# A change to a kernel

A Trainium2 kernel in raw Bass. Each change is traced through the code before it is run; then its result is given, and at the end why.

## The inputs

From the reference program:

~~~python
D_MODEL = 1024
BATCH = 1
SEQ = 256
DEPTH = 1
GRID_W = 64
CTX_LEN = 256
NORM_EPS = 1e-6
N_MOD = 6
NA_HEADS = 16
NA_HEAD_DIM = 64
NA_WIDTH = NA_HEADS * NA_HEAD_DIM
NA_KH = 8
NA_KW = 16
ROPE_BASE = 10000.0
SSD_WIDTH = 2 * D_MODEL
SSD_HEAD_DIM = 64
SSD_HEADS = SSD_WIDTH // SSD_HEAD_DIM
SSD_GROUPS = 4
SSD_STATE = 128
SSD_CONV = 5
SSD_CHUNK = 128
SSD_XBC = SSD_WIDTH + 2 * SSD_GROUPS * SSD_STATE
N_EXPERTS = 16
EXPERT_FF = 2048
EC_CAPACITY_FACTOR = 2
IN_COLS = 3 * NA_WIDTH + SSD_WIDTH + SSD_XBC + 2 * SSD_HEADS + 2 * D_MODEL
DEPTH_2 = 2
HEAD_DIM = 64
A_HEADS = 4
A_VDIM = 2 * HEAD_DIM
B_HEADS = 8
B_BRANCHES = ((128, 1), (512, 4), (2048, 16))
B_BLOCK = 128
C_HEADS = 16
C_Q_RANK = 384
C_KV_RANK = 256
C_NOPE = 64
C_ROPE = 32
C_VDIM = 64
C_SCALE = (C_NOPE + C_ROPE) ** -0.5
IDX_HEADS = 8
IDX_DIM = 64
IDX_ROPE = 32
TOPK_MAX = 256
Q_BLOCK = 128
D_FF = 4 * D_MODEL
PLE_DIM = 256
ROPE_THETA = 10000.0
EPS = 1e-6
N_EVEN = (DEPTH_2 + 1) // 2
F32 = jnp.float32
def setup_inputs(seed=0):
    out = dict(first_inputs(seed))
    for name, value in second_inputs(seed + 1).items():
        if name != "x":
            out[name + "_2"] = value
    return out
def setup_inputs(seed=0):
    import zlib
    import numpy as np
    out = dict(_drawn_inputs(seed))
    spreads = {}
    factors = {'norm_post_ffn': 3.268,
     'na_rpb': 7.136,
     'ssd_d_skip': 4.442,
     'g_cq_2': 2.743,
     'g_ckv_2': 5.435}
    for name, (base, spread) in spreads.items():
        noise = np.random.default_rng([zlib.crc32(name.encode()), seed]).standard_normal(out[name].shape)
        drawn = base * np.exp(spread * noise) if base else spread * noise
        out[name] = jnp.asarray(drawn.astype(out[name].dtype))
    for name, factor in factors.items():
        out[name] = (out[name] * factor).astype(out[name].dtype)
    return out
~~~

## The kernel

This version passes the check below. Parts that the changes do not touch are left out, as marked.

~~~python
from contextlib import ExitStack
import numpy as np
import concourse.bass as bass
from concourse import mybir
F32 = mybir.dt.float32
F32R = mybir.dt.float32r
ALU = mybir.AluOpType
ACT = mybir.ActivationFunctionType
AX = mybir.AxisListType
P = 128
L = 256
TT = L // P
D = 1024
KT = D // P
# ... lines 15 to 17 left out
SLOTS = 4
# ... lines 19 to 21 left out
SSD_W, SSD_HEADS, SSD_G, SSD_N, CONV = 2048, 32, 4, 128, 5
GB = SSD_W // SSD_G // P
GH = SSD_HEADS // SSD_G
NE, FF, CAP = 16, 2048, 32
A_HEADS, B_HEADS = 4, 8
C_HEADS, CQ, CKV, CROPE, CNOPE = 16, 384, 256, 32, 64
# ... lines 28 to 34 left out
LAM_INIT = 0.2
# ... lines 36 to 47 left out
def constants():
# ... lines 49 to 80 left out
    tab = np.stack([na[0] * s, na[1] * s, na[0], na[1], ab[0] * s, ab[1] * s, ab[0], ab[1],
# ... lines 82 to 97 left out
def layouts(v):
# ... lines 99 to 110 left out
    pc = [col(a["b_ada"][0])] + [col(a["norm_" + n][0]) for n in ("pre_mix", "post_mix", "pre_ffn", "post_ffn")]
# ... lines 112 to 163 left out
def build(nc, d, out):
    es = ExitStack()
    with es:
# ... lines 167 to 175 left out
        work = sb("work", [P, WORK])
# ... lines 177 to 183 left out
        tab = late[:, 3 * D:4 * D].rearrange("p (i l) -> p i l", l=L)
# ... lines 185 to 195 left out
        lam = sb("lam", [P, 8])
        sT = sb("sT", [P, KT, 32 + 2 * (ADA_SET - 1)])
        small = sb("small", [P, 64])
        epsc = sb("epsc", [P, 1])
        bank = [es.enter_context(nc.psum_tensor(f"bank{i}", [P, 512], F32)) for i in range(8)]
# ... lines 201 to 204 left out
        def tb(name):
            return (tab_na if name.startswith("na") else tab)[:, TAB.index(name) % 4, :]
        def pc(name, i, n=1):
            return pcol[:, PCOL[name] + i:PCOL[name] + i + n]
        ident, ones = cm("ident"), cm("ones")
# ... lines 210 to 223 left out
        tables_in = sem("tables_in")
        N_TABLES = 5
        x_in = sem("x_in")
        slot_full = [sem(f"slot_full{i}") for i in range(SLOTS)]
        chunk_used = sem("chunk_used")
        stage_end = sem("stage_end")
        gemm_ready, gemm_freed = sem("gemm_ready"), sem("gemm_freed")
        rows_ready = sem("rows_ready")
        dve_step, act_step, pool_step = sem("dve_step"), sem("act_step"), sem("pool_step")
# ... lines 233 to 237 left out
        sq_done, std_done, xn_done, tr_ready = (sem(n) for n in ("sq_done", "std_done", "xn_done", "tr_ready"))
        post_squared, post_gained, post_std, x_done, norm_std, norm_done, turn_ready, hn_made = (sem(n) for n in (
# ... lines 240 to 246 left out
        def stepper(eng, s):
            def link(ins):
                counts[id(s)] = counts.get(id(s), 0) + 1
                ins.then_inc(s, 1)
                eng.wait_ge(s, counts[id(s)])
            return link
# ... lines 253 to 262 left out
        GROUP, groups = {}, 0
        for name, n in ([(f"{t}{h}", 4) for h in (0, 1) for t in "qkv"] + [("dt", 1)]
                        + [(f"{t}{g}", n) for g in range(SSD_G) for t, n in (("xs", 4), ("bc", 2), ("z", 4))]
                        + [("gates", 16), ("na", 8), ("ssd", 8)]
                        + [("aq", 4), ("ak", 4), ("av", 2), ("bq", 4), ("bk", 4), ("bv", 2), ("up0", 32), ("ple0", 4)]
# ... lines 268 to 270 left out
        CHUNK, chunks, NAME_OF = {}, [], {}
        used = [0]
        SPLIT = []
        def chunk(name, src, kt, n, released=None, split=False):
            if released is None:
                used[0] += 1
                released = (chunk_used, used[0])
            CHUNK[name] = len(chunks)
            NAME_OF[len(chunks)] = name
            chunks.append((src, kt, n, released))
            if split:
                assert kt * n <= SLOT // 2
                SPLIT.append(name)
        def ada_chunk(i):
            chunk(f"ada{i}", d["w_ada"][0, i], KT, 512, (ada_ready, i + 1))
        for i in range(ADA_FIRST):
# ... lines 287 to 293 stand in the diff
        def narrow_chunk(name, src, n, group_end):
            chunk(name, src, KT, n, (gemm_ready, group_end), True)
        for h in (0, 1):
            for i, t in enumerate("qkv"):
                if t == "v":
# ... lines 299 to 311 left out
        for u in range(4):
            for k in range(2):
                chunk(f"ssd_{u}{k}", d["w_ssd"][k, u], KT, 256, (gemm_ready, GROUP["ssd"] + 2 * u + 2) if k else None, True)
        ROWS = {}
        nrows = [0]
        def rows_chunks(name, w, split=False):
            ROWS[name] = nrows[0]
            nrows[0] += 4
            for h in range(2):
                for u in range(1 + split):
                    n = D // (1 + split)
                    chunk(f"{name}{h}{u}", w[u, h], n // P, 512,
                          (rows_ready, ROWS[name] + 3 + h), split)
        rows_chunks("out", d["w_out"], True)
        FIRST_EXPERT, EXPERT_KEPT = len(chunks), 8
# ... lines 327 to 368 left out
        def slot(name):
            c = CHUNK[name]
            _, kt, n, _ = chunks[c]
            return ring[:, c % SLOTS, 0:kt * n].rearrange("p (t n) -> p t n", t=kt)
        hi_made, lo_made = sem("hi_made"), sem("lo_made")
        def halves_of(name, memory):
            c = CHUNK[name]
            _, kt, n, _ = chunks[c]
            return [memory[:, c % SLOTS, i * SLOT // 2:i * SLOT // 2 + kt * n] for i in range(2)]
        def split_upper(act, name):
            c = CHUNK[name]
            act.wait_ge(slot_full[c % SLOTS], slot_count(c))
            act.copy(halves_of(name, ring_parts)[1], halves_of(name, ring)[0]).then_inc(hi_made, 1)
        def split_lower(dve, name):
            lo, hi = halves_of(name, ring_parts)
            dve.wait_ge(hi_made, SPLIT.index(name) + 1)
            dve.tensor_tensor(lo, halves_of(name, ring)[0], hi, ALU.subtract).then_inc(lo_made, 1)
        PIECE = 512
        def split_lower_pool(pool, name):
            lo, hi = halves_of(name, ring_parts)
            whole = halves_of(name, ring)[0]
            _, kt, n, _ = chunks[CHUNK[name]]
            pool.wait_ge(hi_made, SPLIT.index(name) + 1)
            for c in range(0, kt * n, PIECE):
                ins = pool.tensor_tensor(lo[:, c:c + PIECE], whole[:, c:c + PIECE], hi[:, c:c + PIECE], ALU.subtract)
            ins.then_inc(lo_made, 1)
# ... lines 395 to 398 left out
        def split_chunk(pe, name):
            _, kt, n, _ = chunks[CHUNK[name]]
            pe.wait_ge(lo_made, SPLIT.index(name) + 1)
            lo, hi = (x.rearrange("p (t n) -> p t n", t=kt) for x in halves_of(name, ring_parts))
# ... lines 403 to 409 left out
        def wait_chunk(pe, name):
            c = CHUNK[name]
            pe.wait_ge(slot_full[c % SLOTS], slot_count(c))
        def feat_groups(pe, name, blocks, rows, t0, t1, first, n_groups, ready=None):
            for i in range(n_groups):
                n, block = first + i, blocks + i
                w = split_chunk(pe, name if name in CHUNK else f"{name}_{block // 2}")
                c = block % 2 * P
                if n >= 4:
                    pe.wait_ge(gemm_freed, n - 3)
                for k in range(KT):
                    if ready is not None and i == 0:
                        ready(pe, k)
                    last = product3(pe, bank[n % 4][:, 0:t1 - t0], [x[:, k, c:c + P] for x in w], [x[:, k, t0:t1] for x in rows],
                                    k == 0, k == KT - 1)
                last.then_inc(gemm_ready, 1)
# ... lines 426 to 487 left out
        MERGE, EXPERTS, ATTENTION, MLP, PLE, LATENT = range(6)
        POSTED, NORMED, SCALED = [0, 1, 2, 3, 5, 6], [0, 1, 4], [2, 5]
        x_halves = [[xres[:, t, 512 * h:512 * h + 512] for h in range(2)] for t in range(TT)]
        hn = work[:, 0:KT * L].rearrange("p (k l) -> p k l", k=KT)
        xnm = work[:, KT * L:KT * L + TT * D].rearrange("p (t n) -> p t n", t=TT)
        AFTER_N = KT * L + TT * D
        hn_parts = parts_in_work("hn_parts", [P, 2, AFTER_N // L, L], 0)
        hn_hi, hn_lo = (hn_parts[:, i, 0:KT, :] for i in range(2))
        def root_of_rows(act, halves, junk, c, done, squared=None, first=0, scale=1.0, between=None):
            link = stepper(act, act_step)
            for h, (ready, n, src) in enumerate(halves):
                if h and between is not None:
                    between()
                act.wait_ge(ready, n)
                square = act.activation(junk[h], src, ACT.Square, scale=scale, accum_out=small[:, c + h:c + h + 1])
                if squared is None:
                    link(square)
                else:
                    square.then_inc(squared, 1)
                    act.wait_ge(squared, first + h + 1)
# ... lines 508 to 516 stand in the diff
            dve.wait_ge(x_done, 4 * end + 2 * t + 2)
            dve.wait_ge(norm_std, 2 * NORMED.index(end) + t + 1)
            link(dve.reciprocal(small[:, c:c + 1], small[:, c - 1:c]))
            for h in range(2):
                dve.tensor_scalar(xnm[:, t, 512 * h:512 * h + 512], x_halves[t][h], small[:, c:c + 1], None, ALU.mult).then_inc(norm_done, 1)
        def turn_bank(end, t, j):
            if end in (PLE, PLE + 3):
# ... lines 524 to 529 stand in the diff
                if k % 4 == 0:
                    wait_turned(pe, end, 3 + k // 4)
            return ready
        def wait_turned(pe, end, n):
# ... lines 534 to 540 stand in the diff
                    pe.wait_ge(x_done, 4 * end + 2 * t + j + 1)
                    src = xres[:, t, :]
                for k in range(4):
                    last = pe.transpose(turn_bank(end, t, j)[:, k * P:(k + 1) * P], src[:, (4 * j + k) * P:(4 * j + k + 1) * P], ident)
                last.then_inc(turn_ready, 1)
        def turned_tile(dve, end, t, mul=None, parts=False, lower=None):
            link = stepper(dve, dve_step)
            lower = hn_lo if lower is None else lower
            for j in range(2):
                dve.wait_ge(turn_ready, 4 * end + 2 * t + j + 1)
                dst = hn[:, 4 * j:4 * j + 4, t * P:(t + 1) * P]
                src = turn_bank(end, t, j)[:, :].rearrange("p (k q) -> p k q", k=4)
                if mul is None and parts:
                    hi, lo = (x[:, 4 * j:4 * j + 4, t * P:(t + 1) * P] for x in (hn_hi, gate_lo))
                    link(dve.tensor_copy(hi, src))
                    dve.tensor_tensor(lo, src, hi, ALU.subtract).then_inc(hn_made, 1)
                    continue
                if mul is None:
                    dve.tensor_copy(dst, src).then_inc(hn_made, 1)
                    continue
                m = mul[:, 4 * j:4 * j + 4].unsqueeze(2).broadcast_to([P, 4, P])
                if not parts:
                    dve.tensor_tensor(dst, src, m, ALU.mult).then_inc(hn_made, 1)
                    continue
                if end in SCALED and t == 0:
                    dve.wait_ge(upper_made, 2 * KT + 2 * SCALED.index(end) + j + 1)
                else:
                    link(dve.tensor_tensor(hn_hi[:, 4 * j:4 * j + 4, t * P:(t + 1) * P], src, m, ALU.mult))
                for k in range(4):
                    i = 4 * j + k
                    ins = dve.scalar_tensor_tensor(lower[:, i, t * P:(t + 1) * P], src[:, k, :], mul[:, i:i + 1],
                                                   hn_hi[:, i, t * P:(t + 1) * P], ALU.mult, ALU.subtract)
                ins.then_inc(hn_made, 1)
# ... lines 574 to 576 left out
        def post_act(act, end, ready, counts_of, junk, t, between=None):
            scale = 1.0
            if end - 1 in SCALED:
                act.wait_ge(std_done, FIRST_ROOTS + SCALED.index(end - 1) + 1)
                scale = inverse_square(t)
# ... lines 582 to 584 left out
        def square_of_half(act, end, i, junk):
            t, h = i // 2, i % 2
            act.wait_ge(x_done, 4 * end + i + 1)
            act.activation(junk, x_halves[t][h], ACT.Square, accum_out=small[:, 48 + i:49 + i]).then_inc(sq_done, 1)
        def inverse_squares(dve, end):
# ... lines 590 to 595 left out
            dve.reciprocal(small[:, INVERSE:INVERSE + 2], small[:, 54:56]).then_inc(std_done, 1)
# ... lines 597 to 604 left out
        def round_tile(act, end, t, mul):
            for j in range(2):
                act.wait_ge(turn_ready, 4 * end + 2 * t + j + 1)
# ... lines 608 to 616 left out
        def gained(dve, end, tmp, t, h):
            dve.wait_ge(post_squared, 4 * POSTED.index(end) + 2 * t + h + 1)
            dst, src, gains = tmp[:, 2 * t + h, :], bank[4 + 2 * t + h][:, :], grow[:, 512 * h:512 * h + 512]
            if end - 1 in SCALED:
                dve.scalar_tensor_tensor(dst, src, inverse_square(t), gains, ALU.mult, ALU.mult).then_inc(post_gained, 1)
            else:
                dve.tensor_tensor(dst, src, gains, ALU.mult).then_inc(post_gained, 1)
        def residual(dve, end, tmp, t):
            link = stepper(dve, dve_step)
            c = 36 + 8 * t
            dve.wait_ge(post_std, 2 * POSTED.index(end) + t + 1)
            link(dve.reciprocal(small[:, c:c + 1], small[:, c - 1:c]))
            dve.wait_ge(post_gained, 4 * POSTED.index(end) + 2 * t + 2)
            for h in range(2):
                x = x_halves[t][h]
                dve.scalar_tensor_tensor(x, tmp[:, 2 * t + h, :], small[:, c:c + 1], x, ALU.mult, ALU.add).then_inc(x_done, 1)
        def close_dve(dve, end, tmp, mul=None, parts=False, together=False, before_last=None):
            for h in range(2):
                gained(dve, end, tmp, 0, h)
            residual(dve, end, tmp, 0)
            if end in NORMED and not together:
                norm_dve(dve, end, 0)
            gained(dve, end, tmp, 1, 0)
            if not together:
                turned_tile(dve, end, 0, mul, parts)
            gained(dve, end, tmp, 1, 1)
            residual(dve, end, tmp, 1)
            if together:
                norm_dve(dve, end, 0)
                norm_dve(dve, end, 1)
                turned_tile(dve, end, 0, mul, parts)
            elif end in NORMED:
                norm_dve(dve, end, 1)
            if before_last is not None:
                before_last(dve)
            turned_tile(dve, end, 1, mul, parts)
# ... lines 653 to 669 left out
        x_taken, ctx_taken, x_made, ctx_made = sem("x_taken"), sem("ctx_taken"), sem("x_made"), sem("ctx_made")
        mul1_ready, first_halves = sem("mul1_ready"), sem("first_halves")
        def first_root(act, i):
            act.wait_ge(sq_done, 2 * i + 2)
            act.activation(small[:, 8 + 2 * i:10 + 2 * i], small[:, 2 * i:2 * i + 2], ACT.Sqrt, bias=epsc[:, :], scale=1.0 / D).then_inc(std_done, 1)
        def first_norm(dve, i, src, xn):
# ... lines 676 to 678 left out
            for t in range(TT):
                dve.tensor_scalar(xn[:, t, :], src[:, t, :], small[:, 16 + 2 * i + t:17 + 2 * i + t], None, ALU.mult).then_inc(xn_done, 1)
        def turn_rows(pe, xn, g, b):
# ... lines 682 to 685 left out
            last.then_inc(tr_ready, 1)
# ... lines 687 to 697 left out
        def ada_act(act):
# ... lines 699 to 707 left out
            hi, whole = halves_of("q0_0", ring_parts)[1], halves_of("q0_0", ring)[0]
# ... lines 709 to 727 left out
        def ada_pool(pool):
            lo, hi = halves_of("q0_0", ring_parts)
            whole = halves_of("q0_0", ring)[0]
            pool.wait_ge(hi_made, 1)
            for c in range(1024, 2048, PIECE):
                ins = pool.tensor_tensor(lo[:, c:c + PIECE], whole[:, c:c + PIECE], hi[:, c:c + PIECE], ALU.subtract)
# ... lines 734 to 768 left out
        def ada_dve(dve):
# ... lines 770 to 782 left out
            lo, hi = halves_of("q0_0", ring_parts)
# ... lines 784 to 845 left out
        def rope_act(act, group, extra=None):
# ... lines 847 to 856 left out
        def rope_pe(pe, group, swap):
            n = rope_n["pe"]
            rope_n["pe"] += 1
            pe.wait_ge(gemm_freed, group + 1)
            if n >= 2:
                pe.wait_ge(swap_freed, n if 8 <= n < 16 else n - 1)
            pe.matmul(swap_bank(n)[:, 0:L], cm(swap), raw[:, n % 2, :], start=True, stop=True).then_inc(swap_ready, 1)
        def roped_groups(pe, name, rows, t1, swap, between, ready=None, extra={}):
            n = GROUP[name]
            for b in range(4):
                feat_groups(pe, name, b, rows, 0, t1, n + b, 1, ready if b == 0 else None)
                if b:
                    rope_pe(pe, n + b - 1, swap)
                if b in extra:
                    extra[b](pe)
            between()
            rope_pe(pe, n + 3, swap)
        def rope_dve(dve, cos, sin, outs):
            link = stepper(dve, dve_step)
            n = rope_n["dve"]
            rope_n["dve"] += 1
            dve.wait_ge(swap_ready, n + 1)
            if n:
                dve.wait_ge(rope_done, n)
            link(dve.tensor_tensor(rp[:, 0, :], raw[:, n % 2, :], cos, ALU.mult))
            dve.tensor_tensor(rp[:, 1, :], swap_bank(n)[:, 0:L], sin, ALU.mult).then_inc(swap_freed, 1)
            dve.wait_ge(swap_freed, n + 1)
            for i, (dst, p0, p1) in enumerate(outs):
                ins = dve.tensor_tensor(dst, rp[p0:p1, 0, :], rp[p0:p1, 1, :], ALU.add)
                if i < len(outs) - 1:
                    link(ins)
            ins.then_inc(rope_done, 1)
# ... lines 889 to 894 left out
        class Attention:
# ... lines 896 to 907 left out
            together = 2
# ... lines 909 to 932 left out
        def att_dve(dve, A, after, lam_of=None, between={}):
# ... lines 934 to 997 left out
        def head_values(A, v, PT, heads, causal, first, store, banks=(4, 5)):
# ... lines 999 to 1013 left out
            def after(dve, u):
# ... lines 1015 to 1056 left out
        def first_queries(pe):
# ... lines 1058 to 1061 left out
            def parts(name):
                lo, hi = (v.rearrange("p (t n) -> p t n", t=KT) for v in halves_of(name, ring_parts))
                return hi, lo
            hi, lo = parts("q0_0")
# ... lines 1066 to 1082 left out
            hi, lo = parts("q0_1")
# ... lines 1084 to 1332 left out
        sp = work[:, dt_at:dt_at + 6 * 256].rearrange("p (i t h) -> p i t h", i=6, t=4)
# ... lines 1334 to 1744 left out
        def ssd_dve(dve):
# ... lines 1746 to 1750 left out
            def convolve(g, b):
# ... lines 1752 to 1758 left out
                for k in range(1, CONV):
                    ins = dve.scalar_tensor_tensor(c, x[:, :, k:k + L], pc("conv_w", m * CONV + k), c, ALU.mult, ALU.add)
# ... lines 1761 to 1779 left out
            def weight(g, i):
# ... lines 1781 to 1789 left out
                for dr in range(2):
                    h = slice(32 * dr + GH * g, 32 * dr + GH * g + GH)
                    if i < 2:
                        ins = dve.tensor_tensor(per_head(xdt[:, dr, i, :]), src, spread(dtv[:, i, h]), ALU.mult)
                        if dr == 0:
                            link(ins)
                    else:
                        ins = dve.tensor_tensor(per_head(xw[:, dr, i - 2, :]), src, spread(wctx[:, i - 2, h]), ALU.mult)
                        ins.then_inc(xw_done, 1)
                if i >= 2:
                    dve.wait_ge(xw_done, 4 * g + 2 * (i - 1))
                    ins = dve.drain()
# ... lines 1802 to 1814 left out
            def add_carried(g):
                for dr in range(2):
                    for t in range(TT):
# ... lines 1818 to 1820 left out
                        ins = dve.tensor_tensor(yoff[:, t, :], yoff[:, t, :], yo2, ALU.add)
# ... lines 1822 to 1983 left out
        tmp5 = work[:, r5.at:r5.at + 4 * 512].rearrange("p (j n) -> p j n", j=4)
# ... lines 1985 to 2061 left out
        def gather(pe, half, first, last):
            experts = slice(HALF * half, HALF * half + HALF)
            for k in range(first, last):
# ... lines 2065 to 2067 left out
                for t in range(TT):
# ... lines 2069 to 2072 left out
                    done = pe.matmul(b, xn_lo[:, t, k * P:(k + 1) * P], pick5[:, t, experts], start=False, stop=t == TT - 1)
# ... lines 2074 to 2151 left out
        FE = FIRST_EXPERT
# ... lines 2153 to 2305 left out
        tab_in, pT_in = sem("tab_in"), sem("pT_in")
# ... lines 2307 to 2327 left out
        def ple_piece(pe, l, i, k):
# ... lines 2329 to 2334 left out
            ins = pe.matmul(ple_bank(l, i)[:, :], pT[:, k, t * P:(t + 1) * P], xnm[:, k, 512 * h:512 * h + 512], start=k == 0, stop=k == 1)
# ... lines 2336 to 2347 left out
        def mlp_pe(pe, l):
            for i in range(UPS):
                w = split_chunk(pe, f"up{l}{i}")
                for b in range(2):
                    n = GROUP[f"up{l}"] + 2 * i + b
                    pe.wait_ge(gemm_freed, n - 3)
                    for k in range(KT):
                        if i == 0 and b == 0 and k % 4 == 0:
                            wait_turned(pe, (ATTENTION, LATENT)[l], 3 + k // 4)
                        hi, lo = (x[:, k, b * P:(b + 1) * P] for x in w)
# ... lines 2358 to 2386 left out
        def mlp_act(act, l):
# ... lines 2388 to 2392 left out
            for i in range(UPS):
                if i in SQUARE_CHUNKS:
                    square_of_half(act, SCALED[l], SQUARE_CHUNKS.index(i), square_junk)
                for m in (2 * i, 2 * i + 1):
# ... lines 2397 to 2400 left out
                    act.copy(hid_s[:, m % HID_BUFS, :], bank[n % 4][:, L:2 * L]).then_inc(hid_crossed, 1)
# ... lines 2402 to 2415 left out
        def mlp_dve(dve, l):
            units = units_of(l)
            dve.wait_ge(lo_made, SPLIT.index(units[SPLIT_EARLY]))
            split_lower(dve, units[SPLIT_EARLY])
            def lower_hid(m):
                dve.wait_ge(hid_rounded, 2 * UPS * l + m + 1)
                dve.tensor_tensor(hid_lo[:, m, :], hid_s[:, m % HID_BUFS, :], hid_hi[:, m, :], ALU.subtract).then_inc(hid_made, 1)
# ... lines 2423 to 2457 left out
        def load_grow(pool, i):
            pool.wait_ge(x_done, 4 * (EXPERTS, ATTENTION, MLP, LATENT)[i] + 4)
            pool.dma_start(grow[:, :], d["g_post"][i:i + 1, :].partition_broadcast(P).rearrange("q o n -> q (o n)")).then_inc(grow_loaded, 16)
# ... lines 2461 to 2501 left out
        def ple_dve(dve, l):
            link = stepper(dve, dve_step)
            for t in range(TT):
# ... lines 2505 to 2511 left out
                dve.wait_ge(x_done, 4 * (PLE + 3 * l) + 2 * t + 2)
                if l == 0:
                    if t == 1:
                        split_lower(dve, "cin0_1")
                    norm_dve(dve, PLE, t)
# ... lines 2517 to 2522 left out
        q_ab = {t: r6.take(4, L) for t in "ab"}
        k_ab = {t: r6.take(4, L) for t in "ab"}
        v_ab = {t: r6.take(TT, 512) for t in "ab"}
        s_ab, pr_ab = r6.take(SOFT, L), r6.take(4, L)
        PT = r6.take(2, 2, TT, P)
        first_map = r6.take(L)
        oA, squared_a = r6.take(8, P), r6.take(P)
        obT = r6.take(KT, L)
        sub = r6.take(4, 8)
        lam_sub_sum, lam_sub_root, av_ready, av_stored, sub_done, sub_ready, sub_out = (sem(n) for n in (
            "lam_sub_sum", "lam_sub_root", "av_ready", "av_stored", "sub_done", "sub_ready", "sub_out"))
# ... lines 2534 to 2539 left out
        counted["units"] += STEPS_A + 2 * (STEPS - STEPS_A)
        counted["values"] += 2 * (STEPS - STEPS_A)
        def place_of_step(s):
            return ("a", s // 2, s % 2) if s < STEPS_A else ("b", (s - STEPS_A) // 2, s % 2)
        def units_to(s):
# ... lines 2545 to 2567 stand in the diff
                        rope_act(act, GROUP[t + m] + b)
                        if b % 2:
                            ab_split(split_upper, act, f"{t}{m}_{b // 2}")
                if t == "a":
                    for i in range(TT):
# ... lines 2573 to 2592 stand in the diff
                for b in range(4):
                    rope_dve(dve, tb("ab_kc"), tb("ab_ks"), [(k_ab[t][:, b, :], 0, 128)])
                    if b % 2:
                        ab_split(split_lower, dve, f"{t}k_{b // 2}")
                for u in range(2):
                    ab_split(split_lower, dve, f"{t}v_{u}")
        def ab_att_pe(pe):
            def scores(s):
# ... lines 2601 to 2609 left out
                for i in range(2):
                    half = slice(64 * i, 64 * i + 64)
                    pe.matmul(bank[i][:, 0:w], q_ab[t][half, blk, qt * P:(qt + 1) * P], k_ab[t][half, blk, 0:w],
                              start=True, stop=True).then_inc(att_scores, 1)
            def turn(s):
# ... lines 2615 to 2618 left out
                for i in range(1 if t == "a" else 2):
                    for k in range(qt + 1):
                        last = pe.transpose(bank[2][:, L * i + k * P:L * i + (k + 1) * P], pr_ab[:, soft_slot(s, i), k * P:(k + 1) * P], ident)
# ... lines 2622 to 2653 left out
            def turn_a():
                pe.wait_ge(sub_done, 1)
                for u in range(8):
                    last = pe.transpose(bank[6 + u // 4][:, u % 4 * P:(u % 4 + 1) * P], oA[:, u, :], ident)
                    if u % 4 == 3:
                        last.then_inc(sub_ready, 1)
            def out_rows(t, h, u, half):
                wait_chunk(pe, f"o0{h}{u}")
                w = slot(f"o0{h}{u}")
                if u == 0:
                    pe.wait_ge(sub_out, 2 if t else half + 1)
# ... lines 2665 to 2699 left out
        def ab_att_act(act):
# ... lines 2701 to 2707 left out
            def copy_turned(s):
# ... lines 2709 to 2716 left out
                act.copy(PT[:, s % 2, 0:sides, 0:qt + 1, :], src[:, 0:sides, 0:qt + 1, :]).then_inc(att_copied, sides)
            def store(s):
                t, blk, qt = place_of_step(s)
                if t == "a":
                    act.wait_ge(av_ready, s + 1)
                    act.copy(oA[:, s, :], bank[3][:, 0:P]).then_inc(av_stored, 1)
                    return
                act.wait_ge(att_out, OUT0 + s - STEPS_A + 1)
                act.copy(obT[:, 4 + blk, qt * P:(qt + 1) * P], bank[3][:, 0:P]).then_inc(att_stored, 1)
            for s in range(STEPS + 3):
# ... lines 2727 to 2730 left out
                if s == STEPS:
                    act.activation(small[:, 20:21], epsc[:, :], ACT.Sqrt)
                if 1 <= s <= STEPS:
                    copy_turned(s - 1)
                if s in (7, 9):
                    take_rows(act, "b", (s - 7) // 2)
                if s == 10:
                    act.wait_ge(lam_sub_sum, 3)
# ... lines 2739 to 2752 stand in the diff
                if s >= 2:
                    dve.wait_ge(att_probs, units_to(s - 1))
                for i in range(2):
                    j = soft_slot(s, i)
                    dve.wait_ge(att_scores, SETS0 + 2 * s + i + 1)
                    dve.tensor_tensor_reduce(out=s_ab[:, j, 0:w], in0=bank[i][:, 0:w], in1=mask_of("ab".index(t), qt), scale=-1.0, scalar=3e38,
                                             op0=ALU.add, op1=ALU.min, accum_out=stat[:, LEAST, j:j + 1]).then_inc(att_biased, 1)
            def probs(s):
# ... lines 2761 to 2766 left out
                link(dve.reciprocal(stat[:, SHARE, j:j + 2], stat[:, TOTAL, j:j + 2]))
# ... lines 2768 to 2772 left out
                link(dve.tensor_tensor(stat[:, SHARE, j + 1:j + 2], stat[:, SHARE, j + 1:j + 2], lam[:, 5:6], ALU.mult))
                dve.scalar_tensor_tensor(pr_ab[:, j, 0:w], s_ab[:, j + 1, 0:w], stat[:, SHARE, j + 1:j + 2], first_map[:, 0:w],
                                         ALU.mult, ALU.add).then_inc(att_probs, 1)
            def square_a(s):
                dve.wait_ge(av_stored, s + 1)
                ins = dve.tensor_tensor_reduce(out=squared_a, in0=oA[:, s, :], in1=oA[:, s, :], scale=1.0, scalar=0.0,
                                               op0=ALU.mult, op1=ALU.add, accum_out=sub[:, 0, s:s + 1])
                if s == STEPS_A - 1:
                    ins.then_inc(lam_sub_sum, 1)
            def scale_a():
                dve.wait_ge(lam_sub_root, 2)
                link(dve.reciprocal(sub[:, 2, :], sub[:, 1, :]))
                link(dve.tensor_scalar(sub[:, 3, :], sub[:, 2, :], 1.0 - LAM_INIT, None, ALU.mult))
                dve.tensor_tensor(oA, oA, sub[:, 3, :].unsqueeze(2).broadcast_to([P, 8, P]), ALU.mult).then_inc(sub_done, 1)
            for s in range(STEPS + 1):
                if s >= 1:
                    probs(s - 1)
                if s < STEPS:
                    bias(s)
                if 3 <= s < STEPS_A + 3:
# ... lines 2793 to 2798 stand in the diff
        tmp_o = ro.take(4, 512)
        r9 = Region(AFTER_N)
        cct = r9.take(TT, CW)
        krep = r9.take(TT, P)
        kirep = r9.take(TT, P)
# ... lines 2804 to 2828 left out
        AC.together = 1
# ... lines 2830 to 2838 left out
            turned_tile(dve, PLE, t, pc("mix_pre2", 8, 8), True, cin_lo)
        def c_pe(pe):
            rows = hn_hi, cin_lo
            def cin_part(n, t, name, first, kt, width):
                w = split_chunk(pe, name)
                for k in range(kt):
                    if (first + k) % 4 == 0:
                        wait_turned(pe, PLE, 2 * t + (first + k) // 4 + 1)
# ... lines 2847 to 2936 left out
        def c_act(act):
            link = stepper(act, act_step)
            junk = acc.rearrange("p t l -> p (t l)")
            def latent_root(t, j):
# ... lines 2941 to 2943 left out
                act.activation(stc[:, 4 + 2 * j + t:5 + 2 * j + t], stc[:, 2 * j + t:2 * j + t + 1], ACT.Sqrt, bias=epsc[:, :],
                               scale=1.0 / n).then_inc(c_std, 1)
# ... lines 2946 to 3010 left out
        def c_dve(dve):
            link = stepper(dve, dve_step)
            def turned_block(i):
                b = latent_bank(i)
                dve.wait_ge(ct_ready, i + 1)
                if i < 5:
                    gain = pc("cq", i) if i < 3 else pc("ckv", i - 3)
                    dve.wait_ge(lat_rounded, ROUNDED_ROWS + i + 1)
                    ins = dve.scalar_tensor_tensor(latT_lo[:, i, :], b[:, 0:L], gain, latT_hi[:, i, :], ALU.mult, ALU.subtract)
                elif i == 6:
                    for odd in range(2):
                        p = slice(64 - 64 * odd, 128 - 64 * odd)
                        ins = dve.tensor_copy(k_c[p, odd:C_HEADS:2, :], b[p, 0:L].unsqueeze(1).broadcast_to([64, C_HEADS // 2, L]))
                        if not odd:
                            link(ins)
                else:
                    ins = dve.tensor_copy(kiT, b[:, 0:L])
                ins.then_inc(ct_out, 1)
            r0 = CQ + CKV
            def rotate_keys(t):
# ... lines 3031 to 3041 left out
                dve.tensor_copy(kr[:, 2:4, :], cct[:, t, r0 + 64:r0 + 96].unsqueeze(1).broadcast_to([P, 2, 32])).then_inc(c_rot, 1)
# ... lines 3043 to 3061 left out
            dve.wait_ge(tab_in, 48)
            for h in range(IDX_HEADS):
# ... lines 3064 to 3070 left out
                dve.tensor_tensor(qi[:, h, :], bank[g % 4][:, 0:L], tb("ci"), ALU.mult).then_inc(gemm_freed, 1)
# ... lines 3072 to 3088 left out
            dve.wait_ge(lo_made, SPLIT.index("uq_3"))
# ... lines 3090 to 3097 left out
        def _(sp):
            sp.dma_start(cc, d["cc"]).then_inc(first_in, 16)
            sp.dma_start(ident, d["cst"][:, 0:P]).then_inc(first_in, 16)
            def load(c):
                src, kt, n, _ = chunks[c]
                if c >= SLOTS and chunks[c - SLOTS] is not None:
                    sp.wait_ge(*chunks[c - SLOTS][3])
                sp.dma_start(ring[:, c % SLOTS, 0:kt * n], src).then_inc(slot_full[c % SLOTS], 16)
            for c in range(FE):
                load(c)
                if c == ADA_FIRST - 1:
                    sp.dma_start(pcol[:, :], d["pcol"]).then_inc(pcol_in, 16)
                elif c == CHUNK["q0_0"]:
                    sp.dma_start(ctx, d["ctx"].rearrange("(t p) n -> p t n", p=P)).then_inc(ctx_in, 16)
                    sp.dma_start(cst[:, P:NCST], d["cst"][:, P:NCST]).then_inc(tables_in, 16)
                elif c == CHUNK["q0_1"]:
                    sp.dma_start(tab_na, d["tab"][:, 0:4, :]).then_inc(tables_in, 16)
                    sp.dma_start(heads[:, :], d["heads"].partition_broadcast(P).rearrange("q o n -> q (o n)")).then_inc(tables_in, 16)
                    sp.dma_start(tokt[:, :, :, :], d["tokt"]).then_inc(tables_in, 16)
                    sp.dma_start(router[:, :, :], d["w_router"].rearrange("(t p) n -> p t n", p=P)).then_inc(tables_in, 16)
# ... lines 3118 to 3126 left out
            def load_first_expert():
                sources = list(expert_sources(0))
                def bring(k):
                    sp.dma_start(expert_memory(True, k), sources[k]).then_inc(expert_full(True, k)[0], 16)
                sp.wait_ge(gemm_ready, GROUP["ssd"] + 8)
                bring(6)
                bring(7)
                sp.wait_ge(gemm_freed, GROUP["ssd"] + 8)
                bring(2)
                for k in (0, 1, 3, 4):
                    sp.wait_ge(*chunks[FE - SLOTS + FIRST_PLACE[k] - MORE][3])
                    bring(k)
                sp.wait_ge(x_done, 4 * MERGE + 4)
                sp.wait_ge(grow_ready, 4)
                bring(5)
                for k in range(8, 12):
                    sp.wait_ge(*expert_left((0, 1, 3, 4)[k - 8], 0))
                    bring(k)
            def load_expert(e):
                for k, src in enumerate(expert_sources(e)):
                    if k >= PLACES:
                        sp.wait_ge(*expert_left(k - PLACES, e))
                    else:
                        sp.wait_ge(*expert_left(12 - PLACES + k, e - 1))
                    sp.dma_start(expert_memory(False, k), src).then_inc(expert_full(False, k)[0], 16)
            load_first_expert()
            with sp.Fori(1, NE) as e:
                load_expert(e)
            after = FE + EXPERT_KEPT * NE
            for c in range(after, len(chunks)):
# ... lines 3157 to 3165 stand in the diff
                sp.dma_start(out[0, t * P:(t + 1) * P, h], xres[:, t, h]).then_inc(out_in, 16)
            sp.wait_ge(out_in, 48)
        @block.tensor
        def _(pe):
            ada_pe(pe)
            first_half_pe(pe)
# ... lines 3172 to 3182 left out
            for l in range(2):
                if l == 0:
                    for t in range(TT):
                        turn_tile(pe, EXPERTS, t)
# ... lines 3187 to 3193 left out
        def _(act):
# ... lines 3195 to 3199 left out
            att_act(act, NA[1], NA[1].hooks[2], each_step(ssd_ahead_act))
            end_stage(act, "act")
            ssd_act(act)
            merge_act(act)
            route_act(act)
            experts_act(act)
# ... lines 3206 to 3217 stand in the diff
                    c_act(act)
                mlp_act(act, l)
                ple_act(act, l)
        @block.vector
        def _(dve):
            ada_dve(dve)
# ... lines 3224 to 3226 left out
            end_stage(dve, "dve")
            att_dve(dve, NA[1], NA[1].hooks[1], between=each_step(ssd_ahead_dve))
            end_stage(dve, "dve")
            ssd_dve(dve)
            merge_dve(dve)
            route_dve(dve)
# ... lines 3233 to 3239 stand in the diff
                    c_dve(dve)
                mlp_dve(dve, l)
                ple_dve(dve, l)
        @block.gpsimd
        def _(pool):
            ada_pool(pool)
            na_bias_pool(pool, 0, 0, 8)
            na_bias_pool(pool, 1, 0, BIASES)
            end_stage(pool, "pool")
            na_bias_pool(pool, 1, BIASES, 8)
            end_stage(pool, "pool")
            ssd_pool(pool)
# ... lines 3252 to 3263 stand in the diff
                else:
                    ple_pool(pool, 1)
                    c_pool(pool)
                split_early_pool(pool, l)
                load_grow(pool, 2 * l + 1)
# ... lines 3269 to 3278 left out
~~~

## The check

Each version is built for the chip and then run in the instruction-level simulator with its race detector on. The run must end, and the outputs must be finite and agree with the reference within bounds. A version can fail by a data race, a semaphore race, a deadlock, NaN or inf, wrong values, a read of memory that it has not written, or a refusal by the build. The simulator fills memory that was never written with NaN and refuses most reads of bytes that still belong to an earlier tile. The race detector takes semaphore waits and drains, with what follows from them, as order. Queue order serves between TensorE's matmuls and transposes, except in the row-tile case below; on another engine it does not order a compute instruction's write after an earlier compute instruction's read, whatever the distance. It also counts as data races, when nothing orders them, two engines on one PSUM bank and 32-partition quadrant, reads included; two matmuls from different row tiles of one tiling mode into one bank and quadrant; and two Pool instructions in which different Q7 cores both read or both write the same 16 partitions, the cores being counted from each operand's start partition. A wait on an engine's compute instruction covers its earlier compute instructions. Most reads of SBUF or PSUM bytes last written under another tensor's name are refused, padding included.

## Change 1, to the kernel above

~~~diff
--- before.py
+++ after.py
@@ -287,7 +287,7 @@
             ada_chunk(i)
         def feature_chunks(name, w, first, n, group):
             for u in range(n):
-                chunk(f"{name}_{u}", w[0, first + u], KT, 256, (gemm_ready, group + 2 * u + 2), True)
+                chunk(f"{name}_{u}", w[0, first + u], KT, 256, (gemm_ready, group + 2 * u + 2), f"{name}_{u}" != "aq_0")
         def token_chunks(name, w, h, group_end):
             for u in range(2):
                 chunk(f"{name}_{u}", w[u, h], 4, 512, (gemm_ready, group_end) if u else None, True)
@@ -508,9 +508,11 @@
                 if h == 0:
                     link(act.activation(small[:, c + 2:c + 3], small[:, c:c + 1], ACT.Identity, bias=epsc[:, :], scale=1.0 / D))
             act.activation(small[:, c + 3:c + 4], small[:, c + 1:c + 2], ACT.Sqrt, bias=small[:, c + 2:c + 3], scale=1.0 / D).then_inc(done, 1)
-        def norm_act(act, end, t):
+        def norm_act(act, end, t, junk=None):
             root_of_rows(act, [(x_done, 4 * end + 2 * t + h + 1, x_halves[t][h]) for h in range(2)],
-                         [xnm[:, t, 512 * h:512 * h + 512] for h in range(2)], 48 + 8 * t, norm_std)
+                         [xnm[:, t, 512 * h:512 * h + 512] if junk is None else junk for h in range(2)], 48 + 8 * t, norm_std)
+        def root_of_tile(t):
+            return small[:, 52 + 8 * t:53 + 8 * t]
         def norm_dve(dve, end, t):
             link = stepper(dve, dve_step)
             c = 52 + 8 * t
@@ -524,6 +526,8 @@
                 return bank[4 + 2 * t + j]
             if end in (MLP, MLP + 3) and t == 1:
                 return bank[(3, 0)[j]]
+            if end == EXPERTS and t == 0:
+                return bank[1 - j]
             return bank[2 * t + j]
         def halves_turned(end):
             def ready(pe, k):
@@ -534,7 +538,7 @@
             pe.wait_ge(hn_made, 4 * (end - 1) + n)
         def turn_tile(pe, end, t):
             for j in range(2):
-                if end in NORMED and (end, t) != (MERGE, 1):
+                if end in NORMED and end != EXPERTS and (end, t) != (MERGE, 1):
                     pe.wait_ge(norm_done, 4 * NORMED.index(end) + 2 * t + j + 1)
                     src = xnm[:, t, :]
                 else:
@@ -2545,23 +2549,83 @@
             return UNITS0 + s + max(0, s - STEPS_A)
         def soft_slot(s, i):
             return 2 * (s % 2) + i
+        whole_x = xnm.rearrange("p t (k l) -> p (t k) l", l=L)
+        X_BY_DVE, X_BY_ACT, TURNED_ROWS = 4, KT, 8
+        def first_aq_pe(pe):
+            n = GROUP["aq"]
+            wait_chunk(pe, "aq_0")
+            w = slot("aq_0")
+            for b in range(2):
+                pe.wait_ge(gemm_freed, n + b - 3)
+                for k in range(KT):
+                    if b == 0 and k % 4 == 0:
+                        pe.wait_ge(x_taken, X_BY_DVE + k // 4 + 1)
+                        pe.wait_ge(x_made, X_BY_ACT + k // 4 + 1)
+                    last = pe.matmul(bank[(n + b) % 4][:, 0:L], w[:, k, b * P:(b + 1) * P], whole_x[:, k, :], start=k == 0, stop=k == KT - 1)
+                last.then_inc(gemm_ready, 1)
+            rope_pe(pe, n, "swap32")
+            pe.wait_ge(norm_done, 4 * NORMED.index(EXPERTS) + 4)
+            for t in range(TT):
+                last = pe.matmul(bank[7][:, t * P:(t + 1) * P], ones, PT[:, 0, 0, t, :], start=True, stop=True)
+            last.then_inc(tr_ready, 1)
+            def parts_made(pe, k):
+                if k % 4 == 0:
+                    pe.wait_ge(hn_made, 4 * (EXPERTS - 1) + 2 * (k // 4) + 2)
+            for b in (2, 3):
+                feat_groups(pe, "aq", b, (hn_hi, hn_lo), 0, L, n + b, 1, parts_made if b == 2 else None)
+                rope_pe(pe, n + b - 1, "swap32")
+            rope_pe(pe, n + 3, "swap32")
         def ab_proj_pe(pe):
             for t in "ab":
                 for m in "qk":
-                    roped_groups(pe, t + m, (hn_hi, hn_lo), L, "swap32", lambda: None, halves_turned(EXPERTS) if t + m == "aq" else None)
+                    if t + m == "aq":
+                        first_aq_pe(pe)
+                    else:
+                        roped_groups(pe, t + m, (hn_hi, hn_lo), L, "swap32", lambda: None)
                 if t == "a":
                     token_groups(pe, "av", (hn_hi, hn_lo), TT, GROUP["av"])
         def take_rows(act, t, i):
             n = GROUP[t + "v"] + i
             act.wait_ge(gemm_ready, n + 1)
-            act.copy(v_ab[t][:, i, :], (bank[6 + i] if t == "b" else bank[n % 4])[:, :]).then_inc(gemm_freed, 1)
+            act.wait_ge(norm_done, 4 * NORMED.index(EXPERTS) + 4)
+            act.activation(v_ab[t][:, i, :], (bank[6 + i] if t == "b" else bank[n % 4])[:, :], ACT.Copy, scale=root_of_tile(i)).then_inc(gemm_freed, 1)
         def ab_split(split, eng, name):
             if CHUNK[name] + 3 <= CHUNK["bv_1"]:
                 split_after(split, eng, name)
+        def first_tile_act(act):
+            for j in range(2):
+                act.wait_ge(turn_ready, 4 * EXPERTS + j + 1)
+                for k in range(4):
+                    last = act.activation(whole_x[:, 4 * j + k, 0:P], turn_bank(EXPERTS, 0, j)[:, k * P:(k + 1) * P], ACT.Copy,
+                                          scale=pc("mix_pre2", 4 * j + k))
+                last.then_inc(x_made, 1)
+        def close_experts_dve(dve):
+            for t in range(TT):
+                for h in range(2):
+                    gained(dve, EXPERTS, tmp5, t, h)
+                residual(dve, EXPERTS, tmp5, t)
+            for j in range(2):
+                dve.wait_ge(turn_ready, 4 * EXPERTS + 2 + j + 1)
+                dve.tensor_tensor(whole_x[:, 4 * j:4 * j + 4, P:L], turn_bank(EXPERTS, 1, j)[:, :].rearrange("p (k q) -> p k q", k=4),
+                                  pc("mix_pre2", 4 * j, 4).unsqueeze(2).broadcast_to([P, 4, P]), ALU.mult).then_inc(x_taken, 1)
+        def part_x(dve, j):
+            link = stepper(dve, dve_step)
+            dve.wait_ge(x_made, X_BY_ACT + j + 1)
+            dve.wait_ge(x_taken, X_BY_DVE + j + 1)
+            whole, hi, lo = (x[:, 4 * j:4 * j + 4, :] for x in (whole_x, hn_hi, hn_lo))
+            link(dve.tensor_copy(hi, whole))
+            dve.tensor_tensor(lo, whole, hi, ALU.subtract).then_inc(hn_made, 2)
+        def scale_rows_dve(dve):
+            link = stepper(dve, dve_step)
+            dve.wait_ge(norm_std, 2 * NORMED.index(EXPERTS) + 2)
+            link(dve.reciprocal(small[:, 52:61:8], small[:, 51:60:8]))
+            for t in range(TT):
+                ins = dve.tensor_scalar(PT[:, 0, 0, t, :], ident, root_of_tile(t), None, ALU.mult)
+                if t == 0:
+                    link(ins)
+            ins.then_inc(norm_done, 4)
         def ab_proj_act(act):
             split_upper(act, "ak_0")
-            act.wait_ge(lam_sub_sum, 2)
-            act.activation(lam[:, 2:4], lam[:, 0:2], ACT.Exp).then_inc(lam_sub_root, 1)
             for t in "ab":
                 for m in "qk":
                     for b in range(4):
@@ -2573,20 +2637,26 @@
                         take_rows(act, "a", i)
                 for u in range(2):
                     ab_split(split_upper, act, f"{t}v_{u}")
+            act.wait_ge(lam_sub_sum, 2)
+            act.activation(lam[:, 2:4], lam[:, 0:2], ACT.Exp).then_inc(lam_sub_root, 1)
         def ab_proj_dve(dve):
             link = stepper(dve, dve_step)
+            dve.wait_ge(lo_made, SPLIT.index("aq_1"))
+            split_lower(dve, "aq_1")
+            part_x(dve, 0)
+            scale_rows_dve(dve)
+            part_x(dve, 1)
             hv = heads[:, 128:SKIP0].rearrange("p (i d) -> p i d", i=4)
             for i in range(2):
                 dve.tensor_tensor_reduce(out=oA[:, i, 0:HD], in0=hv[:, 2 * i, :], in1=hv[:, 2 * i + 1, :], scale=1.0, scalar=0.0,
                                          op0=ALU.mult, op1=ALU.add, accum_out=lam[:, i:i + 1]).then_inc(lam_sub_sum, 1)
-            dve.wait_ge(lo_made, SPLIT.index("ak_0"))
+            dve.wait_ge(tr_ready, TURNED_ROWS + 1)
+            dve.wait_ge(tab_in, 32)
+            link(dve.tensor_tensor(tab[:, :, :], tab[:, :, :], bank[7][:, 0:L].unsqueeze(1).broadcast_to([P, 4, L]), ALU.mult))
+            rope_dve(dve, tb("ab_qc"), tb("ab_qs"), [(q_ab["a"][:, 0, :], 0, 128)])
             split_lower(dve, "ak_0")
-            dve.wait_ge(tab_in, 32)
-            dve.wait_ge(lam_sub_root, 1)
-            link(dve.tensor_tensor(lam[:, 4:5], lam[:, 2:3], lam[:, 3:4], ALU.subtract))
-            link(dve.tensor_scalar(lam[:, 5:6], lam[:, 4:5], -1.0, -LAM_INIT, ALU.mult, ALU.add))
             for t in "ab":
-                for b in range(4):
+                for b in range(t == "a", 4):
                     rope_dve(dve, tb("ab_qc"), tb("ab_qs"), [(q_ab[t][:, b, :], 0, 128)])
                     if b % 2:
                         ab_split(split_lower, dve, f"{t}q_{b // 2}")
@@ -2739,14 +2809,12 @@
                     act.activation(sub[:, 1, :], sub[:, 0, :], ACT.Sqrt, bias=epsc[:, :], scale=1.0 / P).then_inc(lam_sub_root, 1)
                 if s in (11, 12):
                     take_ple(act, 0, s - 11)
-                if s == 12:
-                    for r in range(2):
-                        act.wait_ge(sub_ready, r + 1)
-                        act.activation(obT[:, 2 * r:2 * r + 2, :], bank[6 + r][:, :].rearrange("p (i l) -> p i l", i=2), ACT.Copy,
-                                       scale=pc("sub", 0)).then_inc(sub_out, 1)
             close_attention_act(act, 0, ATTENTION, rows_ready, [ROWS["o0"] + j + 1 for j in range(4)], tmp_o)
         def ab_att_dve(dve):
             link = stepper(dve, dve_step)
+            dve.wait_ge(lam_sub_root, 1)
+            link(dve.tensor_tensor(lam[:, 4:5], lam[:, 2:3], lam[:, 3:4], ALU.subtract))
+            link(dve.tensor_scalar(lam[:, 5:6], lam[:, 4:5], -1.0, -LAM_INIT, ALU.mult, ALU.add))
             def bias(s):
                 t, blk, qt = place_of_step(s)
                 w = causal_w(qt)
@@ -2793,6 +2861,11 @@
                     square_a(s - 3)
                 if s == 11:
                     scale_a()
+                if s == 12:
+                    for r in range(2):
+                        dve.wait_ge(sub_ready, r + 1)
+                        dve.tensor_scalar(obT[:, 2 * r:2 * r + 2, :], bank[6 + r][:, :].rearrange("p (i l) -> p i l", i=2), pc("sub", 0),
+                                          None, ALU.mult).then_inc(sub_out, 1)
             dve.wait_ge(grow_loaded, 16)
             close_dve(dve, ATTENTION, tmp_o, pc("mlp_pre2", 0, 8), parts=True)
         ro = Region(r6.at)
@@ -3157,9 +3230,9 @@
                 if c < after + SLOTS:
                     sp.wait_ge(*expert_left(12 - SLOTS + c - after, NE - 1))
                 load(c)
-                for l, end, name in ((0, EXPERTS, NAME_OF[after + SLOTS - 1]), (1, PLE, "qi_1")):
+                for l, name, (done, n) in ((0, "ak_0", (hn_made, 4 * (EXPERTS - 1) + 4)), (1, "qi_1", (turn_ready, 4 * PLE + 4))):
                     if c == CHUNK[name]:
-                        sp.wait_ge(turn_ready, 4 * end + 4)
+                        sp.wait_ge(done, n)
                         sp.dma_start(work[:, KT * L:KT * L + TT * D], d["w_ple_proj"][l, 0, 0]).then_inc(tables_in, 16)
             for t, h, done in ((0, slice(0, D), 2), (1, slice(0, 512), 3), (1, slice(512, D), 4)):
                 sp.wait_ge(x_done, 4 * 7 + done)
@@ -3206,12 +3279,12 @@
             for l in range(2):
                 if l == 0:
                     act.activation(small[:, 20:21], epsc[:, :], ACT.Sqrt)
-                    split_upper(act, "aq_0")
                     for t in range(TT):
                         post_act(act, EXPERTS, scattered, [4 + 4 * NE + j + 1 for j in range(4)], tmp5, t)
+                    first_tile_act(act)
+                    split_upper(act, "aq_1")
                     for t in range(TT):
-                        norm_act(act, EXPERTS, t)
-                    split_upper(act, "aq_1")
+                        norm_act(act, EXPERTS, t, obT[:, 0:2, :])
                     ab_proj_act(act)
                     ab_att_act(act)
                 else:
@@ -3233,7 +3306,7 @@
             experts_dve(dve)
             for l in range(2):
                 if l == 0:
-                    close_dve(dve, EXPERTS, tmp5, pc("mix_pre2", 0, 8), parts=True, together=True)
+                    close_experts_dve(dve)
                     ab_proj_dve(dve)
                     ab_att_dve(dve)
                 else:
@@ -3252,12 +3325,10 @@
             route_pool(pool)
             for l in range(2):
                 if l == 0:
-                    split_lower_pool(pool, "aq_0")
-                    split_lower_pool(pool, "aq_1")
+                    load_grow(pool, 0)
                 else:
                     load_grow(pool, 2)
                 if l == 0:
-                    load_grow(pool, 0)
                     pool.wait_ge(rope_done, rope_n["dve"])
                     ple_pool(pool, 0)
                     pool.dma_start(tab[:, 0:3, :], d["tab"][:, 8:11, :]).then_inc(tab_in, 16)
~~~

### Trace

1. Hunks in order.
- `feature_chunks`: `aq_0` leaves `SPLIT`; it stays in the ring whole, as fp32.
- `norm_act`: optional `junk`. `root_of_tile` names `small` columns 52 and 60.
- `turn_bank`: EXPERTS tile 0 uses banks 1, 0. `turn_tile`: EXPERTS waits on `x_done` and transposes `xres`.
- New `whole_x`, a view of `xnm`. New `first_aq_pe`, `first_tile_act`, `close_experts_dve`, `part_x`, `scale_rows_dve`. `take_rows` scales V by the root.
- `ab_proj_*`: tables scaled by bank 7; the lambda work moves.
- `sub_out` evacuation moves from ScalarE to VectorE.
- SP: the `w_ple_proj` DMA into `work[:, KT*L:KT*L+TT*D]` is issued at `ak_0` after `hn_made`, not at the fourth chunk after `turn_ready`.
- Act, vector and pool blocks are rewired; Pool loses its two splits.

2. Shapes of `whole_x`. `xnm` is `work[:, 2048:4096]` as [P, 2, 1024]; with l=256 the view is [P, 8, 256], contiguous. `hn_parts` is [P, 2, 16, 256] at offset 0, so `hn_hi` covers its first 2048 elements, and `whole_x` lies under the unused rows 8 to 15 if the element is 4 bytes. `part_x` then writes no `whole_x` bytes. No collision there.

3. Do the aq groups enter freed banks? `GROUP["aq"]` is 24 + 1 + 40 + 16 + 8 + 8 = 97, so b=0 goes to bank 1 and b=1 to bank 2. Tile 0 with j=0 sits in bank 1, tile 1 with j=0 in bank 2. At k=0 PE waits `x_taken` 5 and `x_made` 9, which are those two evacuations (given hidden earlier totals of 4 and 8). At k=4 the next pair frees banks 0 and 3, needed by b=3 and b=2. The swap `bank[1 - j]` is what makes bank 1 ready at k=0.

4. Counts. `part_x` adds 2 to `hn_made` twice, 4 in all, as two `turned_tile` calls did. `scale_rows_dve` adds 4 to `norm_done`, reaching 8 = 4·1+4. `norm_std` gets 2 from `norm_act`. The `small[:, 51:60:8]` slice is columns 51 and 59, the Sqrt outputs of c=48 and 56. The counts agree. `TURNED_ROWS = 8` depends on hidden `tr_ready` increments.

5. Split order. ScalarE splits `aq_1` then `ak_0`; VectorE waits `lo_made` for `SPLIT.index("aq_1")`, then lowers `aq_1`, later `ak_0`. With `aq_0` out of `SPLIT` the indices follow. `first_aq_pe` waits `slot_full` through `wait_chunk`, and two `gemm_ready` increments release `aq_0`. Sound.

6. Could the engines cycle? PE does aq b=0, b=1, then `rope_pe`, which needs `gemm_freed` from ScalarE's `rope_act`; of the counts raised at this stage, that needs only `gemm_ready`. PE then waits `norm_done`, which VectorE gives after `norm_std`; VectorE waits `tr_ready` only after `part_x(1)`. No cycle in the printed lines.

7. Bank 7: `gained` reads bank 7 for t=1, h=1; PE's `ones` matmuls wait `norm_done` 8, incremented by VectorE later than that read. The product of `ones` with `ident` times the root puts each token's root on every partition, and `tab` columns are tokens, so the fold is arithmetically right: the rotation is linear. V gets the per-partition root. K uses the same scaled tables.

8. Who reads `whole_x`, and when is it overwritten? Writers are ScalarE (`x_made`) and VectorE (`x_taken`). Readers are VectorE in `part_x` and PE in `first_aq_pe`:
`pe.matmul(bank[(n + b) % 4][:, 0:L], w[:, k, ...], whole_x[:, k, :], ...)`, 16 matmuls over b=0, 1 and k=0..7. The overwriter is SP: `sp.wait_ge(done, n)` with `(hn_made, 4 * (EXPERTS - 1) + 4)`, then a DMA into exactly `work[:, 2048:4096]`.

9. Does `hn_made` at its full value cover PE's reads? It comes from VectorE after `split_lower(dve, "aq_1")`, `part_x(0)`, `scale_rows_dve`, `part_x(1)`. Their waits are `lo_made`, `hi_made`, `x_made`, `x_taken`, `norm_std`, and VectorE's own steps. ScalarE's side behind `hi_made` and `norm_std` is `first_tile_act`, `split_upper`, `norm_act`, waiting on `turn_ready`, `slot_full` and `x_done`. The latest PE event in that chain is the second-tile transposes. No `gemm_ready` of group 97 or 98 is in it.

10. Could SP get that order from its own chunk loads? Before `ak_0` it loads `aq_0` and `aq_1`. The group list and the initial `aq_1`, `ak_0` splits put `ak_0` third. The first load that waits for `aq_0`'s release (`gemm_ready`, 97 + 2) is the chunk four places later, `c - SLOTS`, after this DMA. For `c < after + SLOTS` the waits are on expert places. So nothing makes SP wait for PE's 16 reads. The old wait on `turn_ready` was enough because PE only transposed from `xnm`; the new matmuls add a reader that no wait replaces.

11. Is the overlap only formal? PE starts at `x_made` 9, about when VectorE starts `part_x(0)`; PE then issues 16 fp32 matmuls of 256 columns while VectorE does four copies plus small work. Either may finish first, and the Trainium skill states engines are ordered only by semaphores. The race detector has no edge between the DMA write and PE's reads.

12. Remaining places. `norm_act` writes junk to `obT[:, 0:2, :]`, [P, 2, 256] from a [P, 512] source: equal counts, but no printed line shows whether the builder insists on equal shapes. Whether `obT` overlaps `tmp5` depends on the hidden `r5.at` and `r6.at`. Successive junk writes are separated by `link`. The VectorE `sub_out` evacuation keeps its two increments. Whether PE's `turn_a` comes early enough for its wait at s=12 is in lines left out.

13. Weighing: the `whole_x` read by PE against the `w_ple_proj` DMA is unordered on every schedule. The junk shape and hidden regions are only possibilities. The forecast is a data race on `work[:, 2048:4096]`.

Verdict before the run: it fails with a data race (chance of passing: 10 in 100).

### Result

The version failed with a data race.

~~~text
RaceCondition: Single-core race (core 0)
WRITE(work) without proper synchronization with prior op READ(work) which is PE instruction #5229, but this WRITE is only synchronized with PE instructions through #5220. The current op is SDMA packets on HWDGE queue of SP (qSPDynamicHW) engines 0,1,2,3,4,5,6,7,8,9,10,11,12,13,14,15 (#277 on engine 0).
Prior Instruction I-5262 :  PE Matmult wait:S[gemm_freed]>=95 out=[dt.float32@bank2_set:[[512, 128], [1, 256]]] in=[dt.float32@work_set+2048:[[29120, 128], [1, 256]], dt.float32@ring_set+4224:[[16384, 128], [1, 128]]] start_tensor_calc=True stop_tensor_calc=False tile_size=(128, 128) tile_position=(0, 0) 
Current Instruction I-325 :  SP DMACopy wait:S[hn_made]>=4 out=[dt.float32@work_set+2048:[[29120, 128], [1, 2048]]] in=[dt.float32@in_w_ple_proj_set:[[2048, 128], [1, 2048]]] queue=qSPDynamicHW mode=Copy oob_is_err=True cce_op=AluOpType.bypass single_packet=False ant_dge_precooked=True  update:S[tables_in]+=16
~~~

## Trying a fix

Step 10, with 8 and 9, found it. PE #5229 is `first_aq_pe` at b=1, k=0: `gemm_freed` 95, bank 2, `work` column 2048, ring 4096+128. SP's `hn_made` 4 reaches only PE #5220. The DMA also needs `gemm_ready` at `GROUP["aq"] + 2`.

~~~diff
--- before.py
+++ after.py
@@ -3234,4 +3234,6 @@
                     if c == CHUNK[name]:
                         sp.wait_ge(done, n)
+                        if l == 0:
+                            sp.wait_ge(gemm_ready, GROUP["aq"] + 2)
                         sp.dma_start(work[:, KT * L:KT * L + TT * D], d["w_ple_proj"][l, 0, 0]).then_inc(tables_in, 16)
             for t, h, done in ((0, slice(0, D), 2), (1, slice(0, 512), 3), (1, slice(512, D), 4)):
~~~

The sixteenth matmul raises `gemm_ready` to 99, so its wait covers every PE read of `whole_x`; `hn_made` still covers VectorE. `aq_0`, `aq_1` and `ak_0` are loaded first, and those matmuls need no later SP load, so no cycle appears. The remaining risk is a hidden fault after this DMA: the moved `sub_out` evacuation, the lambda work, or a bank shared through left-out lines. Chance of passing: 83 in 100.

The patched version passed the check.

The pass confirms that `gemm_ready` at `GROUP["aq"] + 2` orders the reads before the DMA; the patched version was not run on a chip. The patch cures the fault and keeps the whole change. It gives up an overlap: SP issues nothing after this wait until the 16 matmuls end, likely also the load of `ak_1`. That `aq_1` is loaded earlier, and that no later load is needed, rests on left-out lines.

## Why change 1 failed

The rule comes from the Trainium skill's architecture page: engines synchronize only through semaphores, so a count raised by VectorE orders TensorE's reads only as far as VectorE's waits reach them, directly or through other engines. Before the change, TensorE read `xnm` at this stage only in transposes, and the DMA waited for `turn_ready`, which those transposes raise. A chip could feed projection weights into the aq matmuls; not run.

The trace in hindsight. The forecast was right, and by the real cause. Steps 8 to 10 decided it: the TensorE reads, the `hn_made` chain without `gemm_ready`, and the release wait that comes after the DMA. The message confirms `GROUP["aq"]` = 97 through its wait on 95.

Step 11 is false in "four copies": the two `part_x` calls hold two `tensor_copy` and two subtracts. The verdict does not use it.

Step 4 rested on left-out `tr_ready` counts, step 10 on an inferred chunk order, and step 6's "needs only `gemm_ready`" on the body of `rope_act`, which is left out. The patched version's pass settles for the check the doubts of step 12: the junk shape, a possible overlap of `obT` with `tmp5`, and the place of `turn_a`.

To carry over. When a change adds a read of a buffer that a later DMA or another engine overwrites, check that the overwriter's wait follows, directly or through other waits, from the completion of that read, not only from another engine's reads of the same buffer.
